# A change to a kernel

A Trainium2 kernel in raw Bass. Each change is traced through the code before it is run; then its result is given, and at the end why.

## The inputs

From the reference program:

~~~python
D_MODEL = 1024
BATCH = 1
SEQ = 512
DEPTH = 1
CHUNK = 64
D_MIX = D_MODEL
D_CONV = D_MIX // 2
D_GMLP = D_MIX - D_CONV
CONV_WIDTH = 31
GMLP_HEADS = 8
GMLP_HEAD_DIM = D_GMLP // GMLP_HEADS
GMLP_BLOCK = 128
N_EXPERTS = 32
TOP_K = 4
D_FF = D_MODEL
SWIGLU_ALPHA = 1.702
SWIGLU_LIMIT = 7.0
EXPERT_BLOCK = 256
EPS = 1e-5
kernel_name = "hybrid_conv_gmlp_moe_block"
_drawn_inputs = setup_inputs
def setup_inputs(seed: int = 0) -> dict:
    key = jax.random.key(seed)
    ks = jax.random.split(key, 24)
    f32 = jnp.float32
    nrm = lambda k, shape, s: jax.random.normal(k, shape, f32) * s
    L = DEPTH
    return {
        "x": nrm(ks[0], (BATCH, SEQ, D_MODEL), 1.0),
        "norm1_g": 1.0 + nrm(ks[1], (L, D_MODEL), 0.02),
        "w_in": nrm(ks[2], (L, D_MODEL, 2 * D_CONV + 2 * D_GMLP), D_MODEL ** -0.5),
        "b_in": nrm(ks[3], (L, 2 * D_CONV + 2 * D_GMLP), 0.02),
        "conv_w": nrm(ks[4], (L, CONV_WIDTH, D_CONV), CONV_WIDTH ** -0.5),
        "conv_b": nrm(ks[5], (L, D_CONV), 0.02),
        "conv_ln_g": 1.0 + nrm(ks[6], (L, D_CONV), 0.02),
        "conv_ln_b": nrm(ks[7], (L, D_CONV), 0.02),
        "sg_ln_g": 1.0 + nrm(ks[8], (L, D_GMLP), 0.02),
        "sg_ln_b": nrm(ks[9], (L, D_GMLP), 0.02),
        "sg_w": nrm(ks[10], (L, GMLP_HEADS, GMLP_BLOCK, GMLP_BLOCK), GMLP_BLOCK ** -0.5),
        "sg_b": 1.0 + nrm(ks[11], (L, GMLP_HEADS, GMLP_BLOCK), 0.1),
        "grp_g_conv": 1.0 + nrm(ks[12], (L, D_CONV), 0.02),
        "grp_g_sg": 1.0 + nrm(ks[13], (L, D_GMLP), 0.02),
        "w_out": nrm(ks[14], (L, D_MIX, D_MODEL), D_MIX ** -0.5),
        "b_out": nrm(ks[15], (L, D_MODEL), 0.02),
        "norm2_g": 1.0 + nrm(ks[16], (L, D_MODEL), 0.02),
        "w_router": nrm(ks[17], (L, D_MODEL, N_EXPERTS), D_MODEL ** -0.5),
        "b_router": nrm(ks[18], (L, N_EXPERTS), 0.01),
        "w_exp1": nrm(ks[19], (L, N_EXPERTS, D_MODEL, 2 * D_FF), D_MODEL ** -0.5),
        "b_exp1": nrm(ks[20], (L, N_EXPERTS, 2 * D_FF), 0.02),
        "w_exp2": nrm(ks[21], (L, N_EXPERTS, D_FF, D_MODEL), D_FF ** -0.5),
        "b_exp2": nrm(ks[22], (L, N_EXPERTS, D_MODEL), 0.02),
        "final_g": 1.0 + nrm(ks[23], (D_MODEL,), 0.02),
    }
def setup_inputs(seed=0):
    import zlib
    import numpy as np
    out = dict(_drawn_inputs(seed))
    spreads = {}
    factors = {'sg_ln_g': 9.952,
     'sg_ln_b': 8.276,
     'b_exp1': 6.826,
     'b_exp2': 7.837,
     'final_g': 8.454,
     'b_router': 2.913}
    for name, (base, spread) in spreads.items():
        noise = np.random.default_rng([zlib.crc32(name.encode()), seed]).standard_normal(out[name].shape)
        drawn = base * np.exp(spread * noise) if base else spread * noise
        out[name] = __import__('jax').numpy.asarray(drawn.astype(out[name].dtype))
    for name, factor in factors.items():
        out[name] = (out[name] * factor).astype(out[name].dtype)
    return out
~~~

## The kernel

This version passes the check below. Parts that the changes do not touch are left out, as marked.

~~~python
import concourse.bass as bass
from concourse import mybir
from contextlib import ExitStack
F32 = mybir.dt.float32
BF16 = mybir.dt.bfloat16
I32 = mybir.dt.int32
U32 = mybir.dt.uint32
ALU = mybir.AluOpType
ACT = mybir.ActivationFunctionType
AX = mybir.AxisListType
P = 128
SEQ, D = 512, 1024
TT = SEQ // P
KD = D // P
DC = D // 2
CT = DC // P
WIDTH = 31
HEADS, HD = 8, 64
E, TOPK = 32, 4
FF = D
SLOTS = 64
ITEMS = SEQ * TOPK // SLOTS + E
COLS = ITEMS + 1
HALF = D // 2
PAD_ROW = 2 * SEQ
ROWS = PAD_ROW + P
EPS = 1e-5
ALPHA, LIMIT = 1.702, 7.0
R_BV, R_BU = 0, 512
R_CG, R_CB, R_SG, R_SB = 1024, 1536, 2048, 2560
R_GC, R_GS = 3072, 3584
R_BO, R_G2, R_BR = 4096, 5120, 6144
R_N = R_BR + E
Q_G1, Q_BA, Q_BG, Q_CB, Q_CW = 0, 8, 12, 16, 20
Q_SB = Q_CW + CT * WIDTH
Q_N = Q_SB + HEADS
# ... lines 37 to 39 left out
C_TOK = C_T3I + 96
C_HP, C_CP = C_TOK + TT, C_TOK + TT + 1
C_N = C_CP + 1
# ... lines 43 to 60 left out
def build(nc, x_d, w_in_d, w_out_d, w_r_d, w1_d, w2_d, sgw_d, ebias_d, rows_d, fin_g_d, parts_d,
          const_d, ident_d, out_d):
    h2_d = nc.dram_tensor("h2_rows", (ROWS, HALF), F32, kind="Internal").ap()
    acc_d = nc.dram_tensor("acc_rows", (ROWS, HALF), F32, kind="Internal").ap()
    ctx = ExitStack()
    with ctx:
        def sb(name, shape, dt):
            return ctx.enter_context(nc.sbuf_tensor(name, shape, dt))
        def sem(name):
            return ctx.enter_context(nc.semaphore(name))
        w1_slot = [sb("w1_even", [P, KD * 2 * FF], F32), sb("w1_odd", [P, KD * 2 * FF], F32)]
        w2_slot = sb("w2_slot", [P, KD * D], F32)
        XR = sb("XR", [P, TT * D], F32)
        RW = sb("RW", [P, R_N], F32)
# ... lines 75 to 77 left out
        sel1 = sb("sel1", [96, SLOTS], BF16)
        sel2 = sb("sel2", [96, SLOTS], BF16)
        idx_g = sb("idx_g", [P, 1], I32)
        idx_s = sb("idx_s", [P, 1], I32)
        PS = ctx.enter_context(nc.psum_tensor("PS", [P, 8 * 512], F32))
        def bank(b, n=1):
            return PS[:, b * 512:(b + n) * 512]
# ... lines 85 to 90 left out
        S = w1_slot[1]
# ... lines 92 to 99 left out
        PADW = SEQ + WIDTH - 1
# ... lines 101 to 108 left out
        def rt(n, rows=P):
            a = S[0:rows, ro[0]:ro[0] + n]
            ro[0] += n
            return a
# ... lines 113 to 120 left out
        gate = rt(TT * TOPK).rearrange("p (t e) -> p t e", t=TT)
        hot = rt(TT * TOPK * E).rearrange("p (t k e) -> p t k e", t=TT, k=TOPK)
        mask = rt(TT * E).rearrange("p (t e) -> p t e", t=TT)
        base = rt(E)
        place = rt(TT * E).rearrange("p (t e) -> p t e", t=TT)
        picked = rt(TT * TOPK * E).rearrange("p (t k e) -> p t k e", t=TT, k=TOPK)
        dest = rt(16)
        dest_i = rt(16).bitcast(I32)
        slot_i = rt(16).bitcast(I32)
        item_i = rt(16).bitcast(I32)
        slot_f = rt(16)
        item_f = rt(16)
        n_raw = rt(P, E).bitcast(I32)
        n_sh = rt(P, E).bitcast(I32)
        n_it = rt(P, E)
        ended = rt(COLS, E)
        lim = rt(2, 96)
        began = rt(COLS, 96)
        idx_f = rt(ITEMS)
        o += 4096
        assert ro[0] <= o
        sgwT = S[:, o:o + 1024].rearrange("p (h t) -> p h t", h=HEADS)
        con = S[:, o:o + C_N]
        o += 1024
        prm = S[:, o:o + Q_N]
        o += Q_N
        w_r = S[:, o:o + KD * E].rearrange("p (k e) -> p k e", k=KD)
        o += KD * E
        bn = S[:, o:o + 8 * 6].rearrange("p (t n) -> p t n", t=8)
        o += 48
        ag = S[:, o:o + 16].rearrange("p (t n) -> p t n", t=8)
        o += 16
        assert o <= KD * 2 * FF
        x = XR[:, :].rearrange("p (t n) -> p t n", t=TT)
        ssq1, rst1, ssqc, rstc, ssqs, rsts, ssq2, rst2 = (stat[:, 4 * j:4 * j + 4] for j in range(8))
        rlc, rls, ssqf, rstf = (stat[:, 32 + 4 * j:36 + 4 * j] for j in range(4))
        mean_t = stat[:, 48:52]
        nhalf = stat[:, 56:60]
        gathered, xT, g_s, sig_s, l_s, a_s, aT, y_s = (XR[:, 512 * j:512 * j + 512] for j in range(8))
        idx_all = RW[:, 0:COLS].bitcast(I32)
        gate_all = RW[:, 72:72 + COLS]
        sel_all = RW[0:96, 144:144 + 36].bitcast(BF16)
        item_e = RW[:, 184:184 + COLS].bitcast(I32)
        last_item = RW[:, 256:256 + E].bitcast(I32)
        fin_g = RW[:, R_G2:R_G2 + D]
        fin_x = w1_slot[0][:, 0:TT * D].rearrange("p (t n) -> p t n", t=TT)
        fin_o = w1_slot[0][:, TT * D:2 * TT * D].rearrange("p (t n) -> p t n", t=TT)
        x_loaded = [sem(f"x_loaded{t}") for t in range(TT)]
        win_loaded = [sem(f"win_loaded{q}") for q in range(4)]
        rows_loaded, small_loaded, sgw_loaded = sem("rows_loaded"), sem("small_loaded"), sem("sgw_loaded")
        eb_loaded, wout_loaded, con_loaded = sem("eb_loaded"), sem("wout_loaded"), sem("con_loaded")
        wr_loaded, fin_loaded = sem("wr_loaded"), sem("fin_loaded")
        w1_loaded = [[sem(f"w1_loaded{s}_{k}") for k in range(KD)] for s in range(2)]
        w2_loaded = [sem(f"w2_loaded{q}") for q in range(4)]
        pads_stored, h2_stored, acc_stored = sem("pads_stored"), sem("h2_stored"), sem("acc_stored")
        out_stored = sem("out_stored")
        nhalf_set, zero_set, sgw_masked, eb_split = sem("nhalf_set"), sem("zero_set"), sem("sgw_masked"), sem("eb_split")
        x_sumsq, x_rstd, x_normed, xb_ready = sem("x_sumsq"), sem("x_rstd"), sem("x_normed"), sem("xb_ready")
        ht_psum, ht_v, ht_a = sem("ht_psum"), sem("ht_v"), sem("ht_a")
        gate_psum, value_psum, gate_sig, glu_done = sem("gate_psum"), sem("value_psum"), sem("gate_sig"), sem("glu_done")
        tap_done, conv_done = sem("tap_done"), sem("conv_done")
        v_psum, v_biased, v_gelu, v_stats, v_rstd, v_std, v_ready = (sem(n) for n in (
            "v_psum", "v_biased", "v_gelu", "v_stats", "v_rstd", "v_std", "v_ready"))
        u_psum, u_biased, u_gelu = sem("u_psum"), sem("u_biased"), sem("u_gelu")
        c_psum, c_stats, c_rstd, c_std, c_ln, c_silu, c_sumsq, c_scale, c_normed, cT_psum, cT_ready = (
            sem(n) for n in ("c_psum", "c_stats", "c_rstd", "c_std", "c_ln", "c_silu", "c_sumsq",
                             "c_scale", "c_normed", "cT_psum", "cT_ready"))
        mix_psum, mix_done, s_sumsq, s_scale, s_normed, sT_psum, sT_ready = (sem(n) for n in (
            "mix_psum", "mix_done", "s_sumsq", "s_scale", "s_normed", "sT_psum", "sT_ready"))
        o_psum, x2_ready, x2_sumsq, x2_rstd, h2_ready, h2T_psum, h2T_ready, lg_psum = (sem(n) for n in (
            "o_psum", "x2_ready", "x2_sumsq", "x2_rstd", "h2_ready", "h2T_psum", "h2T_ready", "lg_psum"))
        top_ready, ex_ready, hot_ready = sem("top_ready"), sem("ex_ready"), sem("hot_ready")
        rank_psum, count_psum, n_ready, base_psum, ended_ready, e_psum = (sem(n) for n in (
            "rank_psum", "count_psum", "n_ready", "base_psum", "ended_ready", "e_psum"))
        slots_ready, slots_used, table_psum, tables_ready = (sem(n) for n in (
            "slots_ready", "slots_used", "table_psum", "tables_ready"))
        dve_step, pool_step = sem("dve_step"), sem("pool_step")
        dma_go = sem("dma_go")
        idx_set, gathered_in, x_turned, xT_ready, sel1_set, sel2_set = (sem(n) for n in (
            "idx_set", "gathered_in", "x_turned", "xT_ready", "sel1_set", "sel2_set"))
        w1_used, w2_used, mm1_done, mm2_done = sem("w1_used"), sem("w2_used"), sem("mm1_done"), sem("mm2_done")
        g_ready, l_ready, lg_ready, sig_ready, a_ready = (sem(n) for n in (
            "g_ready", "l_ready", "lg_ready", "sig_ready", "a_ready"))
        a_turned, aT_ready, y_ready, idx_s_set, y_added = (sem(n) for n in (
            "a_turned", "aT_ready", "y_ready", "idx_s_set", "y_added"))
        f_loaded = [sem(f"f_loaded{t}") for t in range(TT)]
        f_sumsq, f_rstd, f_ready = sem("f_sumsq"), sem("f_rstd"), sem("f_ready")
        block = ctx.enter_context(nc.Block())
        HC = KD // 2
        def turned(a, kk):
            h, c = kk // HC, kk % HC
            return a[:, c * P + h * SLOTS:c * P + h * SLOTS + SLOTS]
        @block.sync
        def _(sp):
            for t in range(TT):
                sp.dma_start(x[:, t, :], x_d[t * P:(t + 1) * P, :]).then_inc(x_loaded[t], 16)
            wv = w_in_d.rearrange("(k p) n -> p k n", p=P)
            def piece(q, *spans):
                for lo, hi in spans:
                    sp.dma_start(w_in[:, :, lo:hi], wv[:, :, lo:hi]).then_inc(win_loaded[q], 16)
            piece(0, (DC, DC + 256), (0, 256))
            piece(1, (DC + 256, 2 * DC), (256, DC))
            sp.dma_start(RW[:, :], rows_d.partition_broadcast(P)).then_inc(rows_loaded, 16)
            piece(2, (3 * DC, 4 * DC))
            piece(3, (2 * DC, 3 * DC))
            sp.wait_ge(zero_set, 1)
            sp.dma_start(h2_d[PAD_ROW:ROWS, :], zero_rows).then_inc(pads_stored, 16)
            sp.dma_start(acc_d[PAD_ROW:ROWS, :], zero_rows).then_inc(pads_stored, 16)
            sp.wait_ge(eb_split, 1)
            sp.wait_ge(pads_stored, 32)
            sp.dma_start(w_out[:, :, :], w_out_d.rearrange("(k p) n -> p k n", p=P)).then_inc(wout_loaded, 16)
            w1v = w1_d.rearrange("e (k p) n -> e k p n", p=P)
            w2v = w2_d.rearrange("e (q k p) n -> e q p k n", p=P, k=2)
            def load_w1(e, kk, s):
                sp.dma_start(w1_slot[s][:, kk * 2 * FF:(kk + 1) * 2 * FF], w1v[e, kk]).then_inc(w1_loaded[s][kk], 16)
            def load_w2(e, q):
                sp.dma_start(w2_slot[:, q * 2 * D:(q + 1) * 2 * D].rearrange("p (k n) -> p k n", k=2),
                             w2v[e, q]).then_inc(w2_loaded[q], 16)
# ... lines 239 to 260 left out
            def refill(e, s):
                last = sp.value_load(last_item[0:1, bass.ds(e - 2, 1)], min_val=0, max_val=ITEMS - 1)
                for kk in range(KD):
                    sp.wait_ge(w1_used, last * KD + (kk + 1))
                    load_w1(e, kk, s)
                for q in range(4):
                    sp.wait_ge(w2_used, last * 4 + (q + 1))
                    load_w2(e - 1, q)
            with sp.Fori(1, E // 2) as pair:
                refill(2 * pair, 0)
                refill(2 * pair + 1, 1)
            last = sp.value_load(last_item[0:1, E - 2:E - 1], min_val=0, max_val=ITEMS - 1)
            for q in range(4):
                sp.wait_ge(w2_used, last * 4 + (q + 1))
                load_w2(E - 1, q)
            end = sp.value_load(last_item[0:1, E - 1:E], min_val=E - 1, max_val=ITEMS - 1)
            sp.wait_ge(y_added, end * 16 + 16)
            for t in range(TT):
                sp.dma_start(fin_x[:, t, :],
# ... lines 280 to 286 left out
        def _(pool):
            g = nc.gpsimd
            steps = [0]
            def step(ins):
                steps[0] += 1
                ins.then_inc(pool_step, 1)
                pool.wait_ge(pool_step, steps[0])
            def rstd(out, ssq, n):
                step(g.tensor_scalar(out, ssq, 1.0 / n, EPS, ALU.mult, ALU.add))
                return g.tensor_tensor(out, out, nhalf[:, 0:1], ALU.pow)
# ... lines 297 to 314 left out
            pool.wait_ge(rows_loaded, 16)
            pool.wait_ge(x_normed, TT)
            pool.wait_ge(eb_split, 1)
            for t in range(TT):
                g.tensor_tensor(x[:, t, :], x[:, t, :], RW[:, R_BO:R_BO + D], ALU.add).then_inc(xb_ready, 1)
            for t in range(TT):
                for stats, j, rl, done in ((c_stats, 4 + t, rlc, c_rstd), (v_stats, t, rls, v_rstd)):
                    pool.wait_ge(stats, t + 1)
                    step(g.tensor_scalar(rl[:, t:t + 1], ag[:, j, 1:2], 1.0, EPS, ALU.mult, ALU.add))
                    g.tensor_tensor(rl[:, t:t + 1], rl[:, t:t + 1], nhalf[:, 0:1], ALU.pow).then_inc(done, 1)
            for t in range(TT):
                for std, a, rg, rb, done in ((c_std, tc, R_CG, R_CB, c_ln), (v_std, vg, R_SG, R_SB, v_ready)):
                    pool.wait_ge(std, t + 1)
                    step(g.tensor_tensor(a[:, t, :], a[:, t, :], RW[:, rg:rg + DC], ALU.mult))
                    g.tensor_tensor(a[:, t, :], a[:, t, :], RW[:, rb:rb + DC], ALU.add).then_inc(done, 1)
            for t in range(TT):
                pool.wait_ge(c_sumsq, t + 1)
                rstd(rstc[:, t:t + 1], ssqc[:, t:t + 1], DC).then_inc(c_scale, 1)
            for t in range(TT):
                pool.wait_ge(s_sumsq, t + 1)
                rstd(rsts[:, t:t + 1], ssqs[:, t:t + 1], DC).then_inc(s_scale, 1)
            for t in range(TT):
                pool.wait_ge(x2_sumsq, t + 1)
                rstd(rst2[:, t:t + 1], ssq2[:, t:t + 1], D).then_inc(x2_rstd, 1)
            pool.wait_ge(tables_ready, 1)
            pool.wait_ge(h2_stored, 16 * TT)
            pool.wait_ge(acc_stored, 16 * TT)
            pool.wait_ge(pads_stored, 32)
            end = pool.value_load(last_item[0:1, E - 1:E], min_val=E - 1, max_val=ITEMS - 1)
            def gather(j):
                g.tensor_copy(idx_g[:, :], idx_all[:, bass.ds(j, 1)]).then_inc(idx_set, 1)
                pool.wait_ge(idx_set, j + 1)
                pool.sem_inc(dma_go, 1)
                g.indirect_dma_start(gathered, None, h2_d, bass.IndirectOffsetOnAxis(idx_g[:, :].bitcast(U32), 0)
                                     ).then_inc(gathered_in, 16)
            def add_back(j):
                g.tensor_copy(idx_s[:, :], idx_all[:, bass.ds(j, 1)]).then_inc(idx_s_set, 1)
                pool.wait_ge(idx_s_set, j + 1)
                pool.wait_ge(y_ready, j + 1)
                pool.sem_inc(dma_go, 1)
                g.indirect_dma_start(acc_d, bass.IndirectOffsetOnAxis(idx_s[:, :].bitcast(U32), 0), y_s, None,
                                     compute_op=ALU.add).then_inc(y_added, 16)
            def choose(sel, j):
                return g.tensor_copy(sel[:, :], sel_all[:, bass.ds(j, 1)].broadcast_to([96, SLOTS]))
            def after_mm1(i):
                pool.wait_ge(x_turned, i + 1)
                pool.wait_ge(gathered_in, (i + 1) * 16)
                gather(i + 1)
                pool.wait_ge(mm1_done, i + 1)
                choose(sel1, i + 1).then_inc(sel1_set, 1)
            gather(0)
            choose(sel1, 0).then_inc(sel1_set, 1)
            after_mm1(0)
            choose(sel2, 0).then_inc(sel2_set, 1)
            with pool.Fori(1, end + 1) as i:
                after_mm1(i)
                pool.wait_ge(mm2_done, i)
                choose(sel2, i).then_inc(sel2_set, 1)
                pool.wait_ge(y_added, (i - 1) * 16)
                add_back(i - 1)
            pool.wait_ge(y_added, end * 16)
            add_back(end)
            pool.wait_ge(gathered_in, end * 16 + 32)
            pool.sem_inc(dma_go, 1)
            for t in range(TT):
                pool.wait_ge(f_sumsq, t + 1)
                rstd(rstf[:, t:t + 1], ssqf[:, t:t + 1], D).then_inc(f_rstd, 1)
        @block.scalar
        def _(act):
            s = nc.scalar
            act.dma_start(ident[:, :], ident_d).then_inc(small_loaded, 16)
            act.dma_start(prm, parts_d).then_inc(small_loaded, 16)
            act.dma_start(sgwT[:, :, :], sgw_d).then_inc(sgw_loaded, 16)
            act.dma_start(w_r[:, :, :], w_r_d.rearrange("(k p) e -> p k e", p=P)).then_inc(wr_loaded, 16)
            for j in range(3):
                act.dma_start(eb[32 * j:32 * j + 32, :], ebias_d).then_inc(eb_loaded, 16)
            for t in range(TT):
                act.wait_ge(x_loaded[t], 16)
                s.activation(xn[:, t, :], x[:, t, :], ACT.Square, accum_out=ssq1[:, t:t + 1]).then_inc(x_sumsq, 1)
            act.wait_ge(small_loaded, 32)
            for k in range(1, KD, 2):
                act.wait_ge(ht_psum, k + 1)
                s.activation(hT[:, k, :], bank(7), ACT.Copy, scale=prm[:, Q_G1 + k:Q_G1 + k + 1]).then_inc(ht_a, 1)
            for c in range(CT):
                act.wait_ge(gate_psum, c + 1)
                if c >= 2:
                    act.wait_ge(glu_done, c - 1)
                s.activation(gate_s[:, c % 2, :], bank(2 * (c % 2)), ACT.Sigmoid,
                             bias=prm[:, Q_BG + c:Q_BG + c + 1]).then_inc(gate_sig, 1)
            def gelu(a, t, ready, done):
                act.wait_ge(ready, t + 1)
                s.activation(a[:, t, :], a[:, t, :], ACT.Gelu).then_inc(done, 1)
            for t in range(TT):
                gelu(vg, t, v_biased, v_gelu)
            for t in range(2):
                gelu(ug, t, u_biased, u_gelu)
# ... lines 411 to 419 left out
                act.wait_ge(cT_psum, t + 1)
                s.activation(yT[:, 0:CT, t * P:(t + 1) * P], bank(t).rearrange("p (c n) -> p c n", c=CT),
                             ACT.Copy).then_inc(cT_ready, 1)
            for t in range(TT):
                act.wait_ge(mix_done, HEADS)
                s.activation(vg[:, t, :], ug[:, t, :], ACT.Square, accum_out=ssqs[:, t:t + 1]).then_inc(s_sumsq, 1)
            for t in range(TT):
                act.wait_ge(sT_psum, t + 1)
                s.activation(yT[:, CT:KD, t * P:(t + 1) * P], bank(4 + t).rearrange("p (c n) -> p c n", c=CT),
                             ACT.Copy).then_inc(sT_ready, 1)
            for t in range(TT):
                act.wait_ge(x2_ready, t + 1)
                if t == 0:
                    act.wait_ge(s_normed, TT)
                    act.wait_ge(sT_psum, TT)
                s.activation(h2[:, t, :], x[:, t, :], ACT.Square, accum_out=ssq2[:, t:t + 1]).then_inc(x2_sumsq, 1)
                act.wait_ge(h2T_psum, t + 1)
                if t >= 2:
                    act.wait_ge(lg_psum, t - 1)
                s.activation(h2T[:, t % 2, :], bank(2 * t, 2), ACT.Copy).then_inc(h2T_ready, 1)
            for t in range(TT):
                act.wait_ge(top_ready, t + 1)
                s.activation(ex[:, t, :], top[:, t, 0:TOPK], ACT.Exp, bias=negm[:, t:t + 1],
                             accum_out=exs[:, t:t + 1]).then_inc(ex_ready, 1)
            act.wait_ge(tables_ready, 1)
            end = act.value_load(last_item[0:1, E - 1:E], min_val=E - 1, max_val=ITEMS - 1)
            def turn_x(j):
                act.wait_ge(x_turned, j + 1)
                s.activation(xT, bank(2), ACT.Copy).then_inc(xT_ready, 1)
            def turn_a(j):
                act.wait_ge(a_turned, j + 1)
                s.activation(aT, bank(3), ACT.Copy).then_inc(aT_ready, 1)
            def sigmoid(j):
                act.wait_ge(g_ready, j + 1)
                s.activation(sig_s, g_s, ACT.Sigmoid, scale=ALPHA).then_inc(sig_ready, 1)
            def scale_y(j):
                act.wait_ge(mm2_done, j + 1)
                s.activation(y_s, bank(4), ACT.Copy, scale=gate_all[:, bass.ds(j, 1)]).then_inc(y_ready, 1)
            turn_x(0)
            act.wait_ge(mm1_done, 1)
            turn_x(1)
            sigmoid(0)
            with act.Fori(1, end + 1) as i:
                turn_a(i - 1)
                act.wait_ge(mm1_done, i + 1)
                turn_x(i + 1)
                act.wait_ge(a_ready, i)
                sigmoid(i)
                act.wait_ge(y_added, (i - 1) * 16)
                scale_y(i - 1)
            turn_a(end)
            act.wait_ge(y_added, end * 16)
            scale_y(end)
            for t in range(TT):
                act.wait_ge(f_loaded[t], 16)
                s.activation(fin_o[:, t, :], fin_x[:, t, :], ACT.Square, accum_out=ssqf[:, t:t + 1]).then_inc(f_sumsq, 1)
        @block.vector
        def _(dve):
            v = nc.vector
            steps = [0]
            def step(ins):
                steps[0] += 1
                ins.then_inc(dve_step, 1)
                dve.wait_ge(dve_step, steps[0])
            for t in range(TT):
                dve.wait_ge(x_rstd, t + 1)
                v.tensor_scalar(xn[:, t, :], x[:, t, :], rst1[:, t:t + 1], None, ALU.mult).then_inc(x_normed, 1)
            dve.wait_ge(small_loaded, 32)
            for k in range(0, KD, 2):
                dve.wait_ge(ht_psum, k + 1)
                v.tensor_scalar(hT[:, k, :], bank(6), prm[:, Q_G1 + k:Q_G1 + k + 1], None, ALU.mult).then_inc(ht_v, 1)
            taps = [0]
            def conv(c):
                dve.wait_ge(gate_sig, c + 1)
                dve.wait_ge(value_psum, c + 1)
                v.scalar_tensor_tensor(upad[:, c, WIDTH - 1:], bank(2 * (c % 2) + 1), prm[:, Q_BA + c:Q_BA + c + 1],
                                       gate_s[:, c % 2, :], ALU.add, ALU.mult).then_inc(glu_done, 1)
                dve.wait_ge(glu_done, c + 1)
                if c:
                    dve.wait_ge(conv_done, c)
                sums = [yc[:, c, :], acc1]
                for k in range(WIDTH):
                    w = prm[:, Q_CW + c * WIDTH + k:Q_CW + c * WIDTH + k + 1]
                    u = upad[:, c, k:k + SEQ]
                    if k >= 2:
                        dve.wait_ge(tap_done, taps[0] - 1)
                        ins = v.scalar_tensor_tensor(sums[k % 2], u, w, sums[k % 2], ALU.mult, ALU.add)
# ... lines 507 to 514 left out
            def add_bias(a, t, row, psum, done):
                dve.wait_ge(psum, t + 1)
                v.tensor_tensor(a[:, t, :], bank(4 + t), RW[:, row:row + DC], ALU.add).then_inc(done, 1)
            for c in range(3):
                conv(c)
# ... lines 520 to 543 left out
            for t in range(TT):
                dve.wait_ge(c_scale, t + 1)
                v.scalar_tensor_tensor(tc[:, t, :], tc[:, t, :], rstc[:, t:t + 1], RW[:, R_GC:R_GC + DC],
                                       ALU.mult, ALU.mult).then_inc(c_normed, 1)
            dve.wait_ge(u_gelu, TT)
# ... lines 549 to 554 left out
            for t in range(TT):
                dve.wait_ge(s_scale, t + 1)
                v.scalar_tensor_tensor(ug[:, t, :], ug[:, t, :], rsts[:, t:t + 1], RW[:, R_GS:R_GS + DC],
                                       ALU.mult, ALU.mult).then_inc(s_normed, 1)
            def residual(t):
                dve.wait_ge(o_psum, t + 1)
                dve.wait_ge(xb_ready, t + 1)
                v.tensor_tensor(x[:, t, :], bank(2 * t, 2), x[:, t, :], ALU.add).then_inc(x2_ready, 1)
            def expert_input(t):
                dve.wait_ge(x2_rstd, t + 1)
                v.scalar_tensor_tensor(h2[:, t, :], x[:, t, :], rst2[:, t:t + 1], RW[:, R_G2:R_G2 + D],
                                       ALU.mult, ALU.mult).then_inc(h2_ready, 1)
            def top4(t):
                dve.wait_ge(lg_psum, t + 1)
                step(v.tensor_tensor(lg[:, t, :], bank(2 * t)[:, 0:E], RW[:, R_BR:R_BR + E], ALU.add))
                step(v.max(top[:, t, :], lg[:, t, :]))
                v.tensor_scalar(negm[:, t:t + 1], top[:, t, 0:1], -1.0, None, ALU.mult).then_inc(top_ready, 1)
                step(v.max_index(topi[:, t, :], top[:, t, :], lg[:, t, :]))
                step(v.tensor_copy(topf[:, t, :], topi[:, t, 0:TOPK]))
                step(v.tensor_tensor(hot[:, t, :, :], topf[:, t, :].unsqueeze(2).broadcast_to([P, TOPK, E]),
                                     con[:, C_IO:C_IO + E].unsqueeze(1).broadcast_to([P, TOPK, E]), ALU.is_equal))
                v.tensor_reduce(mask[:, t, :], hot[:, t, :, :].rearrange("p k e -> p e k"), AX.X, ALU.add
                                ).then_inc(hot_ready, 1)
# ... lines 578 to 616 left out
            step(v.tensor_copy(item_f, item_i))
            step(v.tensor_copy(slot_f, slot_i))
            dve.wait_ge(h2_stored, 16 * TT)
            for t in range(TT):
                sf = slot_f.rearrange("p (t k) -> p t k", t=TT)[:, t, :].unsqueeze(2)
                jf = item_f.rearrange("p (t k) -> p t k", t=TT)[:, t, :].unsqueeze(2)
                v.tensor_tensor(slot_hot[:, t, :, :], sf.broadcast_to([P, TOPK, P]),
                                con[:, C_IO2:C_IO2 + P].unsqueeze(1).broadcast_to([P, TOPK, P]), ALU.is_equal)
                if t >= 2:
                    dve.wait_ge(slots_used, t - 1)
                b = item_hot[:, t % 2, :, :, :]
                step(v.tensor_tensor(b[:, :, 0, :], jf.broadcast_to([P, TOPK, ITEMS]),
                                     con[:, C_IO:C_IO + ITEMS].unsqueeze(1).broadcast_to([P, TOPK, ITEMS]),
                                     ALU.is_equal))
                v.tensor_scalar(b[:, :, 1, :], b[:, :, 0, :], con[:, C_TOK + t:C_TOK + t + 1], None, ALU.mult)
                v.tensor_tensor(b[:, :, 2, :], b[:, :, 0, :],
                                gate[:, t, :].unsqueeze(2).broadcast_to([P, TOPK, ITEMS]), ALU.mult
                                ).then_inc(slots_ready, 1)
            dve.wait_ge(e_psum, 1)
            step(v.tensor_copy(item_e, bank(2)[:, 0:COLS]))
            v.memset(gate_all[:, ITEMS:COLS], 0.0)
            step(v.tensor_copy(idx_all[:, ITEMS:COLS], con[:, C_CP:C_CP + 1]))
            dve.wait_ge(table_psum, 1)
            step(v.tensor_scalar(idx_f, bank(7)[:, 0:ITEMS], con[:, C_HP:C_HP + 1], con[:, C_CP:C_CP + 1],
                                 ALU.mult, ALU.add))
            step(v.tensor_tensor(idx_all[:, 0:ITEMS], idx_f, bank(7)[:, ITEMS:2 * ITEMS], ALU.add))
            v.tensor_copy(gate_all[:, 0:ITEMS], bank(7)[:, 2 * ITEMS:3 * ITEMS]).then_inc(tables_ready, 1)
            dve.wait_ge(tables_ready, 1)
            end = dve.value_load(last_item[0:1, E - 1:E], min_val=E - 1, max_val=ITEMS - 1)
            def swiglu(i):
                dve.wait_ge(mm1_done, i + 1)
                v.tensor_scalar(g_s, bank(0), LIMIT, None, ALU.min).then_inc(g_ready, 1)
                v.tensor_scalar(l_s, bank(1), LIMIT, -LIMIT, ALU.min, ALU.max).then_inc(l_ready, 1)
                dve.wait_ge(g_ready, i + 1)
                dve.wait_ge(l_ready, i + 1)
                v.scalar_tensor_tensor(l_s, l_s, 1.0, g_s, ALU.add, ALU.mult).then_inc(lg_ready, 1)
                dve.wait_ge(lg_ready, i + 1)
                dve.wait_ge(sig_ready, i + 1)
            swiglu(0)
            v.tensor_tensor(a_s, l_s, sig_s, ALU.mult).then_inc(a_ready, 1)
            with dve.Fori(1, end + 1) as i:
                dve.wait_ge(a_ready, i)
                swiglu(i)
                dve.wait_ge(a_turned, i)
                v.tensor_tensor(a_s, l_s, sig_s, ALU.mult).then_inc(a_ready, 1)
            dve.wait_ge(fin_loaded, 16)
            for t in range(TT):
                dve.wait_ge(f_rstd, t + 1)
                v.scalar_tensor_tensor(fin_o[:, t, :], fin_x[:, t, :], rstf[:, t:t + 1], fin_g,
                                       ALU.mult, ALU.mult).then_inc(f_ready, 1)
        @block.tensor
        def _(pe):
            mm, tr = nc.tensor.matmul, nc.tensor.transpose
            pe.wait_ge(small_loaded, 32)
            pe.wait_ge(x_normed, TT)
            for k in range(KD):
                if k >= 2:
                    pe.wait_ge(ht_a if k % 2 else ht_v, k // 2)
                for t in range(TT):
                    last = tr(bank(6 + k % 2)[:, t * P:(t + 1) * P], xn[:, t, k * P:(k + 1) * P], ident[:, :])
                last.then_inc(ht_psum, 1)
            pe.wait_ge(ht_v, KD // 2)
            pe.wait_ge(ht_a, KD // 2)
            for c in range(CT):
                pe.wait_ge(win_loaded[c // 2], 32)
                if c >= 2:
                    pe.wait_ge(glu_done, c - 1)
                for col, b, done in ((DC, 0, gate_psum), (0, 1, value_psum)):
                    for k in range(KD):
                        last = mm(bank(2 * (c % 2) + b), w_in[:, k, col + c * P:col + (c + 1) * P], hT[:, k, :],
                                  start=k == 0, stop=k == KD - 1)
                    last.then_inc(done, 1)
            def project(t, col):
                for k in range(KD):
                    last = mm(bank(4 + t), hT[:, k, t * P:(t + 1) * P], w_in[:, k, col:col + DC],
                              start=k == 0, stop=k == KD - 1)
                return last
            pe.wait_ge(win_loaded[2], 16)
            for t in range(TT):
                project(t, 3 * DC).then_inc(v_psum, 1)
            pe.wait_ge(win_loaded[3], 16)
            def project_u(t):
                pe.wait_ge(v_biased, t + 1)
                project(t, 2 * DC).then_inc(u_psum, 1)
# ... lines 701 to 709 left out
            def turn(src, t, b, done):
                for c in range(CT):
                    last = tr(bank(b)[:, c * P:(c + 1) * P], src[:, t, c * P:(c + 1) * P], ident[:, :])
                last.then_inc(done, 1)
# ... lines 714 to 725 left out
            def out_part(t, k0, k1):
                for k in range(k0, k1):
                    for n in range(2):
                        last = mm(bank(2 * t + n), yT[:, k, t * P:(t + 1) * P], w_out[:, k, n * 512:(n + 1) * 512],
                                  start=k == 0, stop=k == KD - 1)
                return last
# ... lines 732 to 742 left out
            def turn_h2(t):
                pe.wait_ge(h2_ready, t + 1)
                for k in range(KD):
                    last = tr(bank(2 * t, 2)[:, k * P:(k + 1) * P], h2[:, t, k * P:(k + 1) * P], ident[:, :])
                last.then_inc(h2T_psum, 1)
            def logits(t):
                pe.wait_ge(h2T_ready, t + 1)
                for k in range(KD):
                    last = mm(bank(2 * t)[:, 0:E], h2T[:, t % 2, k * P:(k + 1) * P], w_r[:, k, :],
                              start=k == 0, stop=k == KD - 1)
                last.then_inc(lg_psum, 1)
# ... lines 754 to 788 left out
            pe.wait_ge(tables_ready, 1)
            end = pe.value_load(last_item[0:1, E - 1:E], min_val=E - 1, max_val=ITEMS - 1)
            def turn_item(src, b, done):
                for c in range(HC):
                    last = tr(bank(b)[:, c * P:(c + 1) * P], src[:, c * P:(c + 1) * P], ident[:, :])
                last.then_inc(done, 1)
            def first_product(i, w, loaded, filled):
                for kk in range(KD):
                    pe.wait_ge(loaded[kk], filled * 16)
                    for b in range(2):
                        for h in range(2):
                            n = kk * 2 * FF + b * FF + h * HALF
                            last = mm(bank(b)[64 * h:64 * h + 64, :], turned(xT, kk), w[:, n:n + HALF],
                                      start=kk == 0, stop=False)
                    last.then_inc(w1_used, 1)
                pe.wait_ge(sel1_set, i + 1)
                for b in range(2):
                    for h in range(2):
                        n = b * FF + h * HALF
                        last = mm(bank(b)[64 * h:64 * h + 64, :], sel1[:, :], bias_parts[:, n:n + HALF],
                                  start=False, stop=True)
                last.then_inc(mm1_done, 1)
            def second_product(i, filled):
                for kk in range(KD):
                    if kk % 2 == 0:
                        pe.wait_ge(w2_loaded[kk // 2], filled * 16)
                    for h in range(2):
                        n = kk * D + h * HALF
                        last = mm(bank(4)[64 * h:64 * h + 64, :], turned(aT, kk), w2_slot[:, n:n + HALF],
                                  start=kk == 0, stop=False)
                    if kk % 2:
                        last.then_inc(w2_used, 1)
                pe.wait_ge(sel2_set, i + 1)
                for h in range(2):
                    n = 2 * FF + h * HALF
                    last = mm(bank(4)[64 * h:64 * h + 64, :], sel2[:, :], bias_parts[:, n:n + HALF],
                              start=False, stop=True)
                last.then_inc(mm2_done, 1)
            pe.wait_ge(gathered_in, 16)
            turn_item(gathered, 2, x_turned)
            pe.wait_ge(xT_ready, 1)
            pe.wait_ge(eb_split, 1)
            first_product(0, w1_slot[0], w1_loaded[0], 1)
            pe.wait_ge(gathered_in, 32)
            turn_item(gathered, 2, x_turned)
            with pe.Fori(1, end + 1) as i:
                e = pe.value_load(item_e[0:1, bass.ds(i, 1)], min_val=0, max_val=E - 1)
                e_before = pe.value_load(item_e[0:1, bass.ds(i - 1, 1)], min_val=0, max_val=E - 1)
                pe.wait_ge(xT_ready, i + 1)
                pe.wait_ge(l_ready, i)
                with pe.If(e % 2 == 0):
                    first_product(i, w1_slot[0], w1_loaded[0], e // 2 + 1)
                with pe.Else():
                    first_product(i, w1_slot[1], w1_loaded[1], e // 2 + 1)
                pe.wait_ge(a_ready, i)
                turn_item(a_s, 3, a_turned)
                pe.wait_ge(gathered_in, (i + 2) * 16)
                turn_item(gathered, 2, x_turned)
                pe.wait_ge(aT_ready, i)
                pe.wait_ge(y_ready, i - 1)
                second_product(i - 1, e_before + 1)
            pe.wait_ge(a_ready, end + 1)
            turn_item(a_s, 3, a_turned)
            pe.wait_ge(aT_ready, end + 1)
            pe.wait_ge(y_ready, end)
            second_product(end, E)
def kernel(**inputs):
    import numpy as np
    import concourse.bacc as bacc
    from concourse.bass_utils import run_bass_kernel_spmd as run
    nc = bacc.Bacc("TRN2", target_bir_lowering=False, num_devices=1)
    a = {k: np.asarray(v) for k, v in inputs.items()}
    const, ident = shape_constants(np)
    def by_partition(row):
        return row.reshape(-1, P).T
    b_in = a["b_in"][0]
    rows = np.concatenate([
        b_in[3 * DC:], b_in[2 * DC:3 * DC], a["conv_ln_g"][0], a["conv_ln_b"][0], a["sg_ln_g"][0], a["sg_ln_b"][0],
        a["grp_g_conv"][0], a["grp_g_sg"][0], a["b_out"][0], a["norm2_g"][0], a["b_router"][0]])
    conv_w = a["conv_w"][0].reshape(WIDTH, CT, P).transpose(2, 1, 0).reshape(P, CT * WIDTH)
    parts = np.concatenate([
        by_partition(a["norm1_g"][0]), by_partition(b_in[:DC]), by_partition(b_in[DC:2 * DC]),
        by_partition(a["conv_b"][0]), conv_w, a["sg_b"][0].T], axis=1)
    arrays = {
        "x": a["x"][0], "w_in": a["w_in"][0], "w_out": a["w_out"][0], "w_r": a["w_router"][0],
        "w1": a["w_exp1"][0], "w2": a["w_exp2"][0],
        "sgw": a["sg_w"][0].transpose(2, 0, 1),
        "ebias": np.concatenate([a["b_exp1"][0], a["b_exp2"][0]], axis=1),
        "rows": rows, "fin_g": a["final_g"], "parts": parts, "const": const, "ident": ident,
    }
    arrays = {f"{k}_in": np.ascontiguousarray(v) for k, v in arrays.items()}
    args = [nc.dram_tensor(k, v.shape, mybir.dt.from_np(v.dtype), kind="ExternalInput").ap()
            for k, v in arrays.items()]
    out = nc.dram_tensor("out", (SEQ, D), F32, kind="ExternalOutput").ap()
    build(nc, *args, out)
    r = run(nc, [arrays], core_ids=[0])
    return r.results[0]["out"].reshape(1, SEQ, D)
~~~

## The check

Each version is built for the chip and then run in the instruction-level simulator with its race detector on. The run must end, and the outputs must be finite and agree with the reference within bounds. A version can fail by a data race, a semaphore race, a deadlock, NaN or inf, wrong values, a read of memory that it has not written, or a refusal by the build. The simulator fills memory that was never written with NaN and refuses most reads of bytes that still belong to an earlier tile.

## Change 1, to the kernel above

~~~diff
--- before.py
+++ after.py
@@ -156,7 +156,8 @@
         rlc, rls, ssqf, rstf = (stat[:, 32 + 4 * j:36 + 4 * j] for j in range(4))
         mean_t = stat[:, 48:52]
         nhalf = stat[:, 56:60]
-        gathered, xT, g_s, sig_s, l_s, a_s, aT, y_s = (XR[:, 512 * j:512 * j + 512] for j in range(8))
+        staged, xT, g_s, sig_s, l_s, a_s, aT, y_s = (XR[:, 512 * j:512 * j + 512] for j in range(8))
+        gathered = RW[:, 512:1024]
         idx_all = RW[:, 0:COLS].bitcast(I32)
         gate_all = RW[:, 72:72 + COLS]
         sel_all = RW[0:96, 144:144 + 36].bitcast(BF16)
@@ -196,8 +197,8 @@
             "slots_ready", "slots_used", "table_psum", "tables_ready"))
         dve_step, pool_step = sem("dve_step"), sem("pool_step")
         dma_go = sem("dma_go")
-        idx_set, gathered_in, x_turned, xT_ready, sel1_set, sel2_set = (sem(n) for n in (
-            "idx_set", "gathered_in", "x_turned", "xT_ready", "sel1_set", "sel2_set"))
+        idx_set, gathered_in, x_staged, x_turned, xT_ready, sel1_set, sel2_set = (sem(n) for n in (
+            "idx_set", "gathered_in", "x_staged", "x_turned", "xT_ready", "sel1_set", "sel2_set"))
         w1_used, w2_used, mm1_done, mm2_done = sem("w1_used"), sem("w2_used"), sem("mm1_done"), sem("mm2_done")
         g_ready, l_ready, lg_ready, sig_ready, a_ready = (sem(n) for n in (
             "g_ready", "l_ready", "lg_ready", "sig_ready", "a_ready"))
@@ -350,26 +351,34 @@
             def add_back(j):
                 g.tensor_copy(idx_s[:, :], idx_all[:, bass.ds(j, 1)]).then_inc(idx_s_set, 1)
                 pool.wait_ge(idx_s_set, j + 1)
-                pool.wait_ge(y_ready, j + 1)
+                pool.wait_ge(y_ready, j + 2)
                 pool.sem_inc(dma_go, 1)
                 g.indirect_dma_start(acc_d, bass.IndirectOffsetOnAxis(idx_s[:, :].bitcast(U32), 0), y_s, None,
                                      compute_op=ALU.add).then_inc(y_added, 16)
             def choose(sel, j):
                 return g.tensor_copy(sel[:, :], sel_all[:, bass.ds(j, 1)].broadcast_to([96, SLOTS]))
+            def after_staged(j):
+                pool.wait_ge(x_staged, j)
+                gather(j)
             def after_mm1(i):
-                pool.wait_ge(x_turned, i + 1)
-                pool.wait_ge(gathered_in, (i + 1) * 16)
-                gather(i + 1)
                 pool.wait_ge(mm1_done, i + 1)
                 choose(sel1, i + 1).then_inc(sel1_set, 1)
+            def change_sel2(i):
+                pool.wait_ge(mm2_done, i)
+                choose(sel2, i).then_inc(sel2_set, 1)
             gather(0)
             choose(sel1, 0).then_inc(sel1_set, 1)
+            after_staged(1)
             after_mm1(0)
             choose(sel2, 0).then_inc(sel2_set, 1)
-            with pool.Fori(1, end + 1) as i:
+            after_staged(2)
+            after_mm1(1)
+            change_sel2(1)
+            add_back(0)
+            with pool.Fori(2, end + 1) as i:
+                after_staged(i + 1)
                 after_mm1(i)
-                pool.wait_ge(mm2_done, i)
-                choose(sel2, i).then_inc(sel2_set, 1)
+                change_sel2(i)
                 pool.wait_ge(y_added, (i - 1) * 16)
                 add_back(i - 1)
             pool.wait_ge(y_added, end * 16)
@@ -455,16 +464,21 @@
             def scale_y(j):
                 act.wait_ge(mm2_done, j + 1)
                 s.activation(y_s, bank(4), ACT.Copy, scale=gate_all[:, bass.ds(j, 1)]).then_inc(y_ready, 1)
+            act.sem_inc(y_ready, 1)
             turn_x(0)
             act.wait_ge(mm1_done, 1)
             turn_x(1)
             sigmoid(0)
-            with act.Fori(1, end + 1) as i:
+            def activate(i):
                 turn_a(i - 1)
                 act.wait_ge(mm1_done, i + 1)
                 turn_x(i + 1)
                 act.wait_ge(a_ready, i)
                 sigmoid(i)
+            activate(1)
+            scale_y(0)
+            with act.Fori(2, end + 1) as i:
+                activate(i)
                 act.wait_ge(y_added, (i - 1) * 16)
                 scale_y(i - 1)
             turn_a(end)
@@ -652,6 +666,12 @@
                 v.scalar_tensor_tensor(l_s, l_s, 1.0, g_s, ALU.add, ALU.mult).then_inc(lg_ready, 1)
                 dve.wait_ge(lg_ready, i + 1)
                 dve.wait_ge(sig_ready, i + 1)
+            def stage(j):
+                dve.wait_ge(gathered_in, j * 16 + 16)
+                v.tensor_copy(staged, gathered).then_inc(x_staged, 1)
+            stage(0)
+            dve.wait_ge(x_turned, 1)
+            stage(1)
             swiglu(0)
             v.tensor_tensor(a_s, l_s, sig_s, ALU.mult).then_inc(a_ready, 1)
             with dve.Fori(1, end + 1) as i:
@@ -659,6 +679,8 @@
                 swiglu(i)
                 dve.wait_ge(a_turned, i)
                 v.tensor_tensor(a_s, l_s, sig_s, ALU.mult).then_inc(a_ready, 1)
+                dve.wait_ge(x_turned, i + 1)
+                stage(i + 1)
             dve.wait_ge(fin_loaded, 16)
             for t in range(TT):
                 dve.wait_ge(f_rstd, t + 1)
@@ -824,13 +846,13 @@
                     last = mm(bank(4)[64 * h:64 * h + 64, :], sel2[:, :], bias_parts[:, n:n + HALF],
                               start=False, stop=True)
                 last.then_inc(mm2_done, 1)
-            pe.wait_ge(gathered_in, 16)
-            turn_item(gathered, 2, x_turned)
+            pe.wait_ge(x_staged, 1)
+            turn_item(staged, 2, x_turned)
             pe.wait_ge(xT_ready, 1)
             pe.wait_ge(eb_split, 1)
             first_product(0, w1_slot[0], w1_loaded[0], 1)
-            pe.wait_ge(gathered_in, 32)
-            turn_item(gathered, 2, x_turned)
+            pe.wait_ge(x_staged, 2)
+            turn_item(staged, 2, x_turned)
             with pe.Fori(1, end + 1) as i:
                 e = pe.value_load(item_e[0:1, bass.ds(i, 1)], min_val=0, max_val=E - 1)
                 e_before = pe.value_load(item_e[0:1, bass.ds(i - 1, 1)], min_val=0, max_val=E - 1)
@@ -842,15 +864,15 @@
                     first_product(i, w1_slot[1], w1_loaded[1], e // 2 + 1)
                 pe.wait_ge(a_ready, i)
                 turn_item(a_s, 3, a_turned)
-                pe.wait_ge(gathered_in, (i + 2) * 16)
-                turn_item(gathered, 2, x_turned)
+                pe.wait_ge(x_staged, i + 2)
+                turn_item(staged, 2, x_turned)
                 pe.wait_ge(aT_ready, i)
-                pe.wait_ge(y_ready, i - 1)
+                pe.wait_ge(y_ready, i)
                 second_product(i - 1, e_before + 1)
             pe.wait_ge(a_ready, end + 1)
             turn_item(a_s, 3, a_turned)
             pe.wait_ge(aT_ready, end + 1)
-            pe.wait_ge(y_ready, end)
+            pe.wait_ge(y_ready, end + 1)
             second_product(end, E)
 def kernel(**inputs):
     import numpy as np
~~~

### Trace

1. The diff, hunk by hunk.
- Views: `staged` takes XR columns 0 to 511, the old place of `gathered`; `gathered` becomes `RW[:, 512:1024]`.
- Semaphores: `x_staged` is new.
- Pool: `add_back(j)` waits for `y_ready` at j + 2; `gather(j)` follows `x_staged >= j` in place of `x_turned` and `gathered_in`; trip 1 is peeled, so the loop runs from 2.
- ACT: `act.sem_inc(y_ready, 1)` is added; trip 1 is peeled through `activate(1)` and `scale_y(0)`.
- DVE: `stage(0)` and `stage(1)` come before `swiglu(0)`, and `stage(i + 1)` ends each trip.
- PE: it turns `staged` behind `x_staged`, and its `y_ready` thresholds rise by one.

2. Is the new home of `gathered` free? RW has R_N = 6144 + 32 = 6176 columns. Columns 512 to 1023 hold the u bias row (R_BU = 512). The tables take 0-64, 72-136, 144-179, 184-248 and 256-287, and `fin_g` takes 5120-6143. The bias row is last needed by DVE for the u projection, and DVE later does `dve.wait_ge(u_gelu, TT)`, which depends on those adds. Pool gathers only after `pool.wait_ge(tables_ready, 1)`, which DVE raises later still. The printed lines show no overlap.

3. Who writes `staged` before the first read? DVE copies `gathered` to it after `dve.wait_ge(gathered_in, j * 16 + 16)`, a full 16 for item 0. The old contents of XR columns 0-511 are x, part of tile 0. Pool waited for `acc_stored` and `h2_stored` before gather 0, so the ordering reaches DVE through `gathered_in`. The copy is a legal SBUF to SBUF fp32 `tensor_copy`, with both operands [128, 512].

4. Can gather j overwrite `gathered` while the copy of j - 1 reads it? Pool waits for `x_staged >= j`, which is j finished copies, 0 to j - 1. Each copy had itself waited for its gather, so `idx_g` is free too and only one gather is in flight on `gathered_in`. This closes at `pool.wait_ge(x_staged, j)`.

5. Can a copy overwrite `staged` while PE turns it? Before `stage(1)` comes `dve.wait_ge(x_turned, 1)`; before `stage(i + 1)` comes `dve.wait_ge(x_turned, i + 1)`, which is items 0 to i turned. No overwrite is possible.

6. The `y_ready` count. ACT's `sem_inc` gives 1 before anything is scaled. `scale_y(j)` then brings it to j + 2, and `add_back(j)` waits for j + 2. PE before `second_product(0)` waits for 1, at i = 2 for 2 (item 0 scaled), and at the end for end + 1 (item end - 1 scaled). `scale_y(0)` itself needs `mm2_done >= 1`, which needs PE past its wait for 1, so only the `sem_inc` can meet that wait. The off-by-one shift is consistent.

7. The peeled trips. Pool before issued gathers 0 and 1, then i + 1 for i = 1 to end; now it issues 0, 1 and 2, then i + 1 for i = 2 to end. Both make end + 2 gathers, and the final wait `end * 16 + 32` agrees. `add_back(0)` lost only a wait for `y_added >= 0`. The `end` value is at least E - 1 = 31, so a loop from 2 is never empty. The increments of `dma_go` keep their number and their order against the add-backs. The ACT peel likewise drops only a wait for 0.

8. Does everything advance? The prologue by hand:
- Pool: gather 0, `gathered_in` = 16. DVE `stage(0)`: `x_staged` = 1.
- Pool: gather 1. PE turns item 0: `x_turned` = 1. ACT `turn_x(0)`: `xT_ready` = 1. DVE `stage(1)`: `x_staged` = 2.
- Pool: `after_mm1(0)` waits for `mm1_done >= 1`. PE runs `first_product(0)`, `mm1_done` = 1, and turns item 1: `x_turned` = 2.
- ACT: `turn_x(1)` needs `x_turned >= 2`, met; `xT_ready` = 2. `sigmoid(0)` gives `sig_ready` = 1.
- DVE: `swiglu(0)` completes, `a_ready` = 1.
- Pool: `sel1` for item 1, then `after_staged(2)` with `x_staged` = 2, gather 2: `gathered_in` reaches 48.

9. Trip 1 by hand.
- PE: `xT_ready >= 2` and `l_ready >= 1` are met. `first_product(1)` runs with `sel1_set` = 2; `mm1_done` = 2. `a_ready >= 1` is met, `turn_item(a_s, 3, a_turned)` gives `a_turned` = 1. Then `pe.wait_ge(x_staged, i + 2)` asks for 3, while the value is 2.
- ACT in `activate(1)`: `turn_a(0)` passes, `mm1_done >= 2` passes, then `turn_x(2)` does `act.wait_ge(x_turned, j + 1)` for 3. The value is 2; the third increment is the turn that PE has not reached. `sigmoid(1)` stands behind this wait.
- DVE in its trip 1: `a_ready >= 1` passes; `swiglu(1)` makes `g_s` and `l_s`, then does `dve.wait_ge(sig_ready, i + 1)` for 2. The value is 1. `stage(2)`, the only source of `x_staged` = 3, stands behind this wait.

10. Does another increment break this ring? `x_staged` is raised only in `stage`, `x_turned` only by the two PE turn sites, and `sig_ready` only in `sigmoid`. Pool, after gather 2, only chooses `sel1` and then waits in `change_sel2(1)` for `mm2_done >= 1`, which PE would give after the blocked wait. Each wait sits on an in-order sequencer stream, so nothing behind it can overtake. In the old code PE's wait was on `gathered_in`, which Pool could supply without DVE; putting the copy behind the swiglu closed the ring: DVE needs `sig_ready` 2 from ACT, ACT needs `x_turned` 3 from PE, PE needs `x_staged` 3 from DVE.

11. Weighing. The buffer, count and `y_ready` checks of steps 2 to 7 all close, so no race or wrong value is expected ahead of the stop. The ring in step 9 does not depend on timing or on data, since `end` is at least 31 and trip 1 always runs. The left-out lines come before this phase or belong to SP loads that raise none of these three semaphores as far as the printed names show. The forecast is a hang in trip 1 of the item loop, with DVE, ACT and PE each waiting on the next.

Verdict before the run: it deadlocks (chance of passing: 3 in 100).

### Result

The version deadlocked.

~~~text
DeadlockException: Deadlock detected!
simulate(): machine quiescent with 16 timeline(s) still parked — deadlock:
  Core 0: ACT waits for PE, PE waits for DVE, DVE waits for ACT.
  The program has branches, so an instruction said to be still to come may never run.
  Core 0: ACT is stuck at I-853 (Activation, kernel.py:457): x_turned (Sem212) is 2 and must be >= 3. PE I-2183 (Matmult, kernel.py:815) would add 1, but comes 3 instructions after I-2180, where PE is stuck.
  Core 0: PE is stuck at I-2180 (Matmult, kernel.py:815): x_staged (Sem211) is 2 and must be >= 3. DVE I-1502 (TensorCopy, kernel.py:671) would add 1, but comes 3 instructions after I-1494, where DVE is stuck.
  Core 0: DVE is stuck a
~~~

## Trying a fix

Step 9 found this ring: the message's ACT at `x_turned` 2 of 3 and PE at `x_staged` 2 of 3 match it; DVE's own line is cut. One repair is to let `stage(i + 1)` run before `swiglu(i)` waits for `sig_ready`.

~~~diff
--- before.py
+++ after.py
@@ -677,9 +677,9 @@
             with dve.Fori(1, end + 1) as i:
                 dve.wait_ge(a_ready, i)
+                dve.wait_ge(x_turned, i + 1)
+                stage(i + 1)
                 swiglu(i)
                 dve.wait_ge(a_turned, i)
                 v.tensor_tensor(a_s, l_s, sig_s, ALU.mult).then_inc(a_ready, 1)
-                dve.wait_ge(x_turned, i + 1)
-                stage(i + 1)
             dve.wait_ge(fin_loaded, 16)
             for t in range(TT):
~~~

At the top of trip i, `stage(i + 1)` needs item i turned, which PE did one trip earlier, and gather i + 1, which Pool issues after `add_back(i - 2)`. Neither needs `swiglu(i)`, so the ring opens. All counts and guards stay: copies still follow `x_turned`, gathers still follow `x_staged`. The remaining risk is an unseen reader of RW columns 512 to 1023 in left-out lines, or a race that the early stop hid; both look small. Chance of passing: 88 in 100.

The patched version passed the check.

The run confirms that the ring is gone and that the shifted counts hold; the patched version was not run on a chip. The patch cures the fault and keeps the staging copy, but `swiglu(i)` now stands behind gather i + 1. By the printed waits, the copy would also fit inside `swiglu(i)`, ahead of the `sig_ready` wait (not run). "after `add_back(i - 2)`" and "one trip earlier" hold from trip 2; in trip 1, gather 2 follows `after_mm1(0)`, and PE turned item 1 before the loop.

## Why change 1 failed

The message shows the rule: an engine's instruction stream does not pass its own unmet wait. Before the change PE's turn waited for `gathered_in`, which Pool supplied in trip i with no help from `swiglu(i)`. The ring depends on no timing or data, so a chip would hang too (not run); the Trainium skill's page "Debugging Trainium Hangs" lists unsatisfiable semaphore waits as a cause of hangs.

The trace in hindsight. The forecast was right. Steps 9 and 10 decided it: the ring, and the copy placed behind the swiglu as its cause. One detail of step 10 is off: it counts "the two PE turn sites", but `turn_item(staged, 2, x_turned)` stands at three places, two before the loop and one in it; the ring is the same. Its clause "which Pool could supply without DVE" holds for gather 2 of trip 1; in the old code a later gather follows an add-back, which needs DVE's earlier trips. The pass of the patched version, which differs only in DVE's order, agrees with steps 2 to 7 on the new home of `gathered`, the single gather in flight, the `y_ready` counts and the peeled trips. Step 2 relied on printed lines for the RW layout, with some lines left out.

To carry over. When a copy stage is put on an engine between a producer and a consumer, trace one loop trip for what stands ahead of the copy in that engine's program order, and check that none of those waits needs, directly or through other engines, what the consumer gives only after this copy.
